# A change to a kernel

A Trainium2 kernel in raw Bass. Each change is traced through the code before it is run; then its result is given, and at the end why.

## The inputs

From the reference program:

~~~python
D_MODEL = 1024
BATCH = 1
SEQ = 256
DEPTH = 1
CHUNK = 64
N_MEM = 256
A_HEADS = 8
A_HEAD_DIM = 64
A_WIDTH = A_HEADS * A_HEAD_DIM
DECAY_LORA = 64
AAA_LORA = 64
GATE_LORA = 128
LNX_EPS = 64e-5
B_BLOCKS = 8
B_WIDTH = 512
B_BLOCK_DIM = B_WIDTH // B_BLOCKS
B_CONV = 4
LRU_C = 8.0
X_HEADS = 4
X_HEAD_DIM = D_MODEL // X_HEADS
D_FF = 2816
FFN_CONV = 3
NORM_EPS = 1e-6
RWKV_COLS = 3 * A_WIDTH + DECAY_LORA + AAA_LORA + GATE_LORA
P_IN = RWKV_COLS + 2 * B_WIDTH + 2 * D_MODEL
DEPTH_2 = 2
Q_BLOCK = 128
EPS = 1e-6
NEG_INF = -1e30
ROPE_THETA = 500000.0
RET_THETA = 10000.0
RET_HEADS = 4
RET_DK = 64
RET_DV = 128
MLA_HEADS = 8
MLA_Q_RANK = 256
MLA_KV_RANK = 128
MLA_NOPE = 64
MLA_ROPE = 32
MLA_DV = 64
DIFF_HEADS = 4
DIFF_HD = 64
DIFF_ROT = DIFF_HD // 4
N_BRANCH = 3
BRANCH_WIDTH = 512
CROSS_HEADS = 4
CROSS_HD = D_MODEL // CROSS_HEADS
IN_WIDTH = sum(IN_SPLITS)
_drawn_inputs = setup_inputs
def setup_inputs(seed=0):
    out = dict(first_inputs(seed))
    for name, value in second_inputs(seed + 1).items():
        if name != "x":
            out[name + "_2"] = value
    return out
def setup_inputs(seed=0):
    import zlib
    import numpy as np
    out = dict(_drawn_inputs(seed))
    spreads = {}
    factors = {'k_k': 7.45,
     'lnx_b': 3.18,
     'b_rg_a': 8.0,
     'b_rg_x': 8.0,
     'norm_x_g': 5.622,
     'norm_mem_g': 3.348,
     'ffn_conv_b': 2.949,
     'mla_q_norm_2': 8.0,
     'mla_kv_norm_2': 4.313,
     'diff_lambda_2': 5.016}
    for name, (base, spread) in spreads.items():
        noise = np.random.default_rng([zlib.crc32(name.encode()), seed]).standard_normal(out[name].shape)
        drawn = base * np.exp(spread * noise) if base else spread * noise
        out[name] = __import__('jax').numpy.asarray(drawn.astype(out[name].dtype))
    for name, factor in factors.items():
        out[name] = (out[name] * factor).astype(out[name].dtype)
    return out
~~~

## The kernel

This version passes the check below. Parts that the changes do not touch are left out, as marked.

~~~python
import math
from contextlib import ExitStack
import numpy as np
import concourse.bass as bass
from concourse import mybir
F32 = mybir.dt.float32
F32R = mybir.dt.float32r
I32 = mybir.dt.int32
ALU = mybir.AluOpType
ACT = mybir.ActivationFunctionType
AX = mybir.AxisListType
MUL, ADD, SUB, MAX, MIN = ALU.mult, ALU.add, ALU.subtract, ALU.max, ALU.min
T = 256
# ... lines 14 to 16 left out
SLACK, SIDE = 256, 64
# ... lines 18 to 25 left out
        self.sem, self.n, self.at, self.known = sem, 0, {}, False
# ... lines 27 to 32 left out
        self.at[name] = self.n
    def now(self):
        return self.sem, self.n
    def after(self, *name):
        return self.sem, self.at[name] if self.known else 1
# ... lines 38 to 44 left out
        self.order, self.held, self.inside, self.bank, self.former = list(range(len(self.tensors))), set(), {}, {}, {}
# ... lines 46 to 58 left out
    def of(self, *name):
        return self.tensors[self.bank[name]]
    def free(self, count, *name):
        self.ended.setdefault(name, {})[count] = count.now()
# ... lines 63 to 67 left out
    def wait_ge(self, sem, n):
        return self
# ... lines 70 to 95 left out
class Order:
    def __init__(self):
        self.steps, self.fill, self.aside, self.quiet, self.still = [], [], [], set(), False
    def put(self, *step):
        if self.still:
            self.quiet.add(len(self.steps))
        self.steps.append(step)
# ... lines 103 to 112 left out
    def filler(self, n=1):
        while n and self.fill:
            if not self.fill[0]:
                self.fill.pop(0)
                continue
            for step in self.fill[0].pop(0):
                if step[0] == "flush":
                    self.flush(step[1])
                elif step[0] in ("keys", "values", "gate2", "branch"):
                    self.work(*step)
                else:
                    self.put(*step)
            n -= 1
# ... lines 126 to 189 left out
def order():
# ... lines 191 to 263 left out
    def cross(p, s, mem=None):
        junction(p, s, 3)
        head("q", s)
        if s != "c":
# ... lines 268 to 273 stand in the diff
        def row(k):
            o.work("out_row", s, k)
        for n in (4, 5):
            o.work("q", s, n)
        o.put("q_out", s, 2)
        o.put("score", s, 0)
        o.work("q", s, 6)
        o.put("score", s, 1)
        o.work("q", s, 7)
        o.put("q_out", s, 3)
        if mem:
            prepare(mem, key_fillers)
        o.put("turn", s, 0)
        o.put("score", s, 2)
        o.put("turn", s, 1)
        o.put("attend", s, 0)
        o.side()
        o.put("score", s, 3)
        o.side()
        o.put("attend", s, 1)
        o.side()
        o.put("turn", s, 2)
        row(0)
        row(1)
        o.put("attend", s, 2)
        o.side()
        o.put("turn", s, 3)
        row(2)
        o.put("attend", s, 3)
        o.side()
        row(3)
        o.put("prow", "f" if s == "c" else ("b", s[1]))
    def ffn(p, s, behind, mid=()):
# ... lines 307 to 315 left out
        o.put("fin_out", s, 0)
        o.put("fin_out", s, 1)
        for n in range(4, 44):
            o.work("fin", s, n)
            if n % 2:
                if n % 4 == 3 and mid:
                    o.put(*mid.pop(0))
                o.put("fin_out", s, n // 2)
        o.put("fin_end", s)
# ... lines 325 to 353 left out
    for tb in range(2):
# ... lines 355 to 433 left out
    tile("py", 0)
    tile("py", 1)
    o.put("turned", 0)
    o.put("pairs", 0)
    tile("py", 2)
# ... lines 439 to 442 left out
    tile("py", 3)
# ... lines 444 to 588 left out
    for at, steps in enumerate(branches):
# ... lines 590 to 637 left out
        for at, half in blocks:
# ... lines 639 to 654 left out
    at = np.arange(T) // 64
# ... lines 656 to 677 left out
for _n, _w in VECS1 + VECS2:
    VEC_AT[_n] = sum(w for _, w in VEC_AT.values()), _w
NV = sum(w for _, w in VEC_AT.values())
# ... lines 681 to 698 left out
def key_width(qb):
    return 128 if qb == 0 else 256
class Memory:
    def __init__(self, nc, ctx):
        def kept(name, shape, dt=F32):
            return ctx.enter_context(nc.sbuf_tensor(name, shape, dt))
        self.cst = kept("cst", [128, NCST])
        self.vec = kept("vec", [128, NV])
        self.rcol = kept("rcol", [128, 4])
        self.st = kept("st", [128, 32])
        self.scr, self.gb, self.stay = kept("scr", [128, 8]), kept("gb", [128, 24]), kept("stay", [128, 14])
        self.rch = kept("rch", [128, 8])
        pad = -((nc.sbuf_base + 31) // 32 * 32) % 512
        if pad:
            kept("pad", [128, pad // 4])
        self.raw = kept("raw", [128, RAW, UT * 128])
        self.whi = kept("whi", [128, SPL, UT * 128], F32R)
# ... lines 716 to 722 stand in the diff
            kb += sum(SLACK for start in SPREAD if kb >= start) / 1024
            off = low + (int(kb * 1024) + 63) // 64 * 64 + lane
            size = 4
            for d in shape[1:]:
                size *= d
            assert off + size <= nc.sbuf_top, (name, off + size, nc.sbuf_top)
            return nc.alloc_sbuf_tensor_at(name, shape, dt, offset=off)
# ... lines 730 to 736 stand in the diff
        self.Yg, self.prow, self.Xn = at("Yg", 98.6, [128, 1024]), at("prow", 102.6, [128, 1024]), at("Xn", 106.6, [128, 2, 1024])
        self.row = at("row", 114.75, [128, 1024])
        self.HH_store, self.HL_store = (at(n, kb, [128, 22 * T + SLACK // 4], F32R) for n, kb in (("HH", 42.5), ("HL", 64.5)))
        self.GP = two("GP", 86.5, 2.04, [128, 2, T + 2])
        self.CV, self.UP = two("CV", 90.57, 2, half), two("UP", 94.57, 2, half)
# ... lines 742 to 745 left out
        self.MT = [two(f"MT{h}", 8 + 16 * h, 4, [128, 4, 4, 64]) for h in range(2)]
        self.AR = [at(f"AR{h}", kb, [128, 2, 2, 2, 128]) for h, kb in enumerate((82.1, 8))]
        self.TM = [at(f"TM{h}", kb, [128, 4, 2, 256]) for h, kb in enumerate((86.1, 12))]
        self.XT = [at(f"XT{h}", kb, [128, 8, 64]) for h, kb in enumerate((118.3, 20))]
        self.BT, self.KT = at("BT", 40, half), at("KT", 42, half)
        self.E1, self.E2, self.E3 = (at(f"E{i + 1}", 44 + 2 * i, half) for i in range(3))
        self.MO, self.YY, self.XX = two("MO", 50, 1, [128, 4, 64]), two("YY", 48, 1, [128, 4, 64]), at("XX", 44, [128, 8, 64])
        self.XAT, self.U, self.GV = at("XAT", 40, half), at("U", 42, [128, 2, 4, 64]), at("GV", 44, [128, 2, 4, 64])
        self.St = at("St", 46, [128, 2, 64])
        self.WC = two("WC", 52, 0.0625, [128, 2, 4])
        self.km, self.w8 = at("km", 52.25, [128, 4]), at("w8", 52.5, [128, 8, 4])
        self.msk = at("msk", 53, [128, NMSK - 1024])
        self.GG, self.BO, self.YA = two("GG", 58, 2, half, lane=SIDE - SLACK), two("BO", 62, 2, half, lane=SIDE - SLACK), two("YA", 66, 2, half)
        self.YH, self.YL = two("YH", 62, 2, half, F32R, SIDE - SLACK), two("YL", 58, 2, half, F32R, SIDE - SLACK)
# ... lines 760 to 762 left out
        self.WH, self.WL = at("WH", 108.3, half, F32R), at("WL", 110.3, half, F32R)
        self.sqw, self.scan, self.sqx = at("sqw", 112.3, four), at("scan", 116.3, [128, 512]), at("sqx", 118.3, four)
        self.XB, self.Ag, self.Xg, self.TH = (at(n, 94.2 + 4 * i, four) for i, n in enumerate(("XB", "Ag", "Xg", "TH")))
# ... lines 766 to 776 stand in the diff
        self.swapped = {"rq": at("RS", 16, four), "qa": at("QS", 20, [128, 1, T]), "mq": at("MS", 24, full8), "dq": at("DS", 32, full8)}
        self.QH, self.QL = at("QH", 8, [128, 3, T], F32R, SIDE), at("QL", 11, [128, 3, T], F32R, SIDE)
        self.rbq, self.rbk = at("rbq", 14, [128, T], lane=SIDE), at("rbk", 15, [128, T], lane=SIDE)
        self.GT = [[at(f"GT{n}{i}", 16 + 8 * n + 2 * i, half) for i in range(4)] for n in range(3)]
        self.DT, self.PR = at("DT", 98.6, [128, 4, 384]), two("PR", 104.6, 1.5, [128, 384])
        self.OR, self.lam = at("OR", 107.6, four), at("lam", 111.65, [128, 8])
        self.s4 = [at(f"s4{i}", 111.75 + i * 0.0625, [128, 8]) for i in range(4)]
        self.E, self.EE, self.PT = two("E", 112, 2, [128, 2, 256]), two("EE", 42.5, 2, [128, 2, 256]), two("PT", 94.5, 2, [128, 2, 256])
        self.BRH = [at(f"BRH{n}", kb, four, F32R, SIDE) for n, kb in enumerate((50.5, 8, 74.5))]
        self.BRL = [at(f"BRL{n}", kb + 4, four, F32R, SIDE) for n, kb in enumerate((50.5, 8, 74.5))]
        self.MG = at("MG", 82.5, full8)
# ... lines 788 to 794 left out
    def low(self, s):
        return self.begun(self.L_store, 8, BEGIN[s][1])
# ... lines 797 to 804 left out
    def att(self, s):
        return self.cross[s != "c"]
    def weights_of(self, n):
        return (self.E[0], self.EE[0], self.E[1], self.EE[1])[n % 4] if n < 8 else self.E[n % 2]
# ... lines 809 to 821 left out
def pair(bank):
    return bank[:, :].rearrange("p (a n) -> p a n", a=2)
# ... lines 824 to 831 left out
def tensor_program(e, m, c, banks, plan, started):
# ... lines 833 to 836 left out
        bank = banks.take(*name, hold=hold)
# ... lines 838 to 850 left out
    def plain(o, l, r, *names, start=True, stop=True):
        mm = e.matmul(o, l, r, start=start, stop=stop, skip_group_check=True)
        if names:
            mm.then_inc(*pe.done(*names))
# ... lines 855 to 869 left out
        bank = bank_for(*stage, n // 2, hold=True) if n % 2 == 0 and quarters[0] == 0 else banks.of(*stage, n // 2)
# ... lines 871 to 876 left out
    def moving(stage, s, spec, K, hs, ls, ready=None, quarters=(0, 4)):
        per = (K + 1) // 2
        col, part = s // per * 512, s % per
        for tb in range(2):
# ... lines 881 to 932 left out
    def out_row(s, k):
        K, name, layer, hs, ls, ready = outward(s)
# ... lines 935 to 943 left out
    def tail(s):
        K, name, layer, hs, ls, ready = outward(s)
        at = {}
        for tb in range(2):
# ... lines 948 to 970 left out
        bank = bank_for(*name)
# ... lines 972 to 975 left out
        bank = bank_for(*name)
# ... lines 977 to 980 left out
    def head(stage, part):
# ... lines 982 to 997 left out
        if part % 2 == 0:
            e.wait_ge(*dve.after("L", s, 1, part // 2))
# ... lines 1000 to 1030 left out
    def begin(s, u):
# ... lines 1032 to 1035 left out
        if u % 2 == 0:
            e.wait_ge(*dve.after("L", s, 0, u // 2))
        for k, i in wide_at[s, u]:
            wide_row(s, 0, k, i)
    def go_on(s, u):
        if u % 2 == 0:
            e.wait_ge(*dve.after("L", s, 1, u // 2))
        for k, i in wide_at[s, u]:
            wide_row(s, 1, k, i, *[("unit", i // UT)] * (k % 2))
    def hidden_turned(s):
        bank = bank_for("ht", s)
# ... lines 1047 to 1052 left out
    def keys(i, n, *quarters):
# ... lines 1054 to 1061 left out
    def values(i, s, *quarters):
# ... lines 1063 to 1076 left out
        bank = bank_for("kn", j)
# ... lines 1078 to 1083 left out
        name, rows, at, x = (("w_lora_up", 64, 0, 0), ("a_lora_up", 64, 64, 0), ("g_lora_up", 128, 0, 1))[n // 4]
# ... lines 1085 to 1093 left out
        bank = bank_for("bonus", hf)
# ... lines 1095 to 1154 left out
        bank = bank_for("gv", hf)
# ... lines 1156 to 1163 left out
    def solve(hf):
        TM, XT = m.TM[hf], m.XT[hf]
        two = [blocks(bank_for("xat", hf, par)) for par in range(2)]
# ... lines 1167 to 1175 left out
        bank = bank_for("u", hf)
# ... lines 1177 to 1181 left out
    def chunk(hf, n):
# ... lines 1183 to 1185 left out
        if n:
            two = [bank_for("us", hf, n, hh) for hh in range(2)]
# ... lines 1188 to 1196 left out
        for h in range(4):
            i, hh = h // 2, h % 2
            rows = slice(64 * hh, 64 * hh + 64)
            plain(b1[rows, 64 * i:64 * i + 64], St[rows, i, :], AR[rows, i, b, 1, 64 * par:64 * par + 64], *[("ys", hf, n)] * (h == 3))
        e.wait_ge(*dve.after("u", hf, n))
        if n < 3:
            bs = bank_for("ds", hf, n)
            for h in range(4):
                i, hh = h // 2, h % 2
                o = bs[64 * hh:64 * hh + 64, 64 * i:64 * i + 64]
                plain(o, TM[rows_t, 1, b, 64 * h:64 * h + 64], U[rows_t, b, h, :], stop=False)
                plain(o, TM[rows_t, 2, b, 64 * h:64 * h + 64], TM[rows_t, 3, b, 64 * h:64 * h + 64], *[("ds", hf, n)] * (h == 3),
                      start=False)
        for h in range(4):
# ... lines 1211 to 1213 left out
            plain(o, U[rows_t, b, h, :], MT[h // 2][rows_t, at, 1, :], stop=False)
            plain(o, TM[rows_t, 3, b, 64 * h:64 * h + 64], MT[h // 2][rows_t, at, 3, :],
# ... lines 1216 to 1226 left out
    def end(hf, p):
        if p > 2:
            return
        bank = bank_for("end", hf, p)
        if p == 0:
            e.wait_ge(*dve.after("ya", hf, 3))
            for q in range(2):
                plain(pair(bank)[:, q, :], C["bd"], m.YA[hf][:, q, :], *[("end", hf, 0)] * q)
            return
        e.wait_ge(*(act.after("sq1", hf) if p == 1 else dve.after("rc8", hf)))
        for tb in range(2):
            t = slice(128 * tb, 128 * tb + 128)
            for q in range(2):
                at = 4 * tb + 2 * q
                if p == 1:
                    plain(bank[:, at:at + 2], m.sq1[:, q, t], C["bd"][:, 0:128:64], *[("end", hf, p)] * (tb == q == 1))
                else:
                    mm = e.transpose(pair(bank)[:, q, t], m.rx[:, 64 * at:64 * at + 128], C["ident"])
# ... lines 1245 to 1254 left out
        name, layer = ("w_cq", 0) if s == "c" else ("cross_wq_2", s[1])
        half(("q", s), n, [full(name, layer, k, 128 * n) for k in range(8)], *split(s))
    def score(s, h):
# ... lines 1258 to 1268 stand in the diff
        e.wait_ge(*dve.after("weight", s, h))
        for qb in range(2):
            for kb in range(2):
                mm = e.transpose(pair(bank)[:, kb, 128 * qb:128 * qb + 128], t["E"][h % 2][:, qb, 128 * kb:128 * kb + 128], C["ident"])
# ... lines 1273 to 1286 stand in the diff
        name, layer = ffn_in(s)
        return full(name, layer, k, 128 * (n // 4 * 2 + n % 2) + 2816 * (n // 2 % 2))
    def fin(s, n):
# ... lines 1290 to 1296 left out
    def q_latent(l):
        bank = bank_for("q_latent", l)
        e.wait_ge(*act.after("qa_sq", l))
        plain(bank[:, 0:T], C["ones"], m.SQ[:, 0, :], stop=False)
        plain(bank[:, 0:T], C["ones"], m.SQ[:, 1, :], ("q_latent", l), start=False)
# ... lines 1302 to 1304 left out
    def mq(l, n):
        half(("mq", l), n, [(("mla_wq_b_2", l, 128 * k, 128, 96 * n, 96, 0, 0),) for k in range(2)],
             [m.QH[:, k, :] for k in range(2)], [m.QL[:, k, :] for k in range(2)], [dve.after("ql", l, k) for k in range(2)])
    def mk(l, n):
        half(("mk", l), n, [(("mla_wkv_b_2", l, 0, 128, 128 * n, 64, 0, 0),)], [m.QH[:, 2, :]], [m.QL[:, 2, :]],
             [dve.after("ql", l, 2)])
    def mv(l, s):
# ... lines 1312 to 1315 left out
        moving(("mv", l), s, spec, 1, [m.QH[:, 2, :]], [m.QL[:, 2, :]])
# ... lines 1317 to 1320 left out
    def lam(l, p):
        if p:
            bank = bank_for("lambda", l)
            e.wait_ge(*dve.after("lam", l, 0))
            plain(bank[:, 0:2], C["ones"], m.lam[:, 0:2], ("lambda", l))
    def ret_score(l, h):
        rows = slice(64 * (h % 2), 64 * (h % 2) + 64)
        qq, kk = m.RQ[rows, h // 2, :], m.RQ[rows, 2 + h // 2, :]
        bank = bank_for("ret_score", l, h)
        e.wait_ge(*dve.after("rope", l, "rq", 2))
        plain(bank[:, 0:256], kk[:, 0:128], qq)
        plain(bank[:, 256:384], kk[:, 128:256], qq[:, 128:256], ("ret_score", l, h))
    def ret_sum(l, h):
        PR = m.PR[h % 2]
        bank = bank_for("ret_sum", l, h)
# ... lines 1336 to 1338 left out
        plain(bank[:, 0:256], m.RV[:, 0, 128 * h:128 * h + 128], PR[:, 0:256], stop=False)
        plain(bank[:, 128:256], m.RV[:, 1, 128 * h:128 * h + 128], PR[:, 256:384], ("ret_sum", l, h), start=False)
# ... lines 1341 to 1345 left out
        bank = bank_for("mla_score", l, n)
        for qb in range(2):
# ... lines 1348 to 1362 left out
    def turned2(l, n):
        bank = bank_for("turned2", l, n)
        e.wait_ge(*dve.after("weight", l, n))
        E = m.weights_of(n)
        for qb in range(2):
# ... lines 1368 to 1370 left out
    def weighed(l, n):
        PT = m.PT[n % 2]
# ... lines 1373 to 1384 left out
        e.wait_ge(*act.after("pt", l, n))
# ... lines 1386 to 1388 left out
        bank = bank_for("head_sums", l, which, heads[0])
# ... lines 1390 to 1396 left out
        bank = bank_for("head_rows", l, which, j)
# ... lines 1398 to 1434 left out
def keys_of(s):
    return 0 if s == "c" else 2 + 2 * s[1]
def values_of(s):
    return keys_of(s) + 1
def vector_program(e, m, c, banks, started):
# ... lines 1440 to 1442 left out
    def remainders(upto):
        while split[0] < min(upto, NU):
# ... lines 1445 to 1447 left out
            e.tensor_tensor(m.wlo[:, n % SPL, :], r, h.bitcast(F32), SUB).then_inc(*c.lo.done(n))
            split[0] += 1
    def tt(o, a, b, op, *names):
        e.tensor_tensor(o, a, b, op).then_inc(*dve.done(*names))
# ... lines 1452 to 1456 left out
    def stt(o, a, s, b, op0, op1, *names):
        e.scalar_tensor_tensor(out=o, in0=a, scalar=s, in1=b, op0=op0, op1=op1).then_inc(*dve.done(*names))
    def copy(o, a, *names):
        e.tensor_copy(o, a).then_inc(*dve.done(*names))
# ... lines 1461 to 1466 left out
    def mem(i, p):
        MEM, mh, ml = m.mem(i)
        name, base = mem_of(i)[1]
        if p < 4:
            for t in (2 * p, 2 * p + 1):
                e.wait_ge(*act.after("mh", i, t))
                stt(ml[:, t, :], MEM[:, t, :], m.vc(name, base + t), mh[:, t, :].bitcast(F32), MUL, SUB, ("ml", i, t))
# ... lines 1474 to 1484 left out
        bank = banks.of("mem_rms", i)
# ... lines 1486 to 1488 left out
    def keys_out(i, p):
        bank = banks.of("keys", i, p)
        e.wait_ge(*pe.after("keys", i, 2 * p + 1))
        if p == 0:
            e.wait_ge(*dve.after("mem_rms", sums_of(i)))
        tt(m.K[:, 2 * p:2 * p + 2, :], pair(bank), bc(m.rbm[:, :], 2), MUL, ("keys", i))
        banks.free(dve, "keys", i, p)
    def mem_cols(i):
# ... lines 1497 to 1503 stand in the diff
        return t[:, tb, 512 * col:512 * col + 512]
    def jy(p, tb, col):
        bank = banks.of("o", p, tb, col)
# ... lines 1507 to 1517 left out
    def jx(p, tb):
        if p == "f":
# ... lines 1520 to 1524 left out
            for col in range(2):
                stt(columns(X, tb, col), columns(X, tb, col), m.per(XS, tb), m.row[:, 512 * col:512 * col + 512], MUL, MUL,
                    ("x", "n", tb, col))
        elif p in POST_ROW:
# ... lines 1529 to 1531 left out
            for col in range(2):
                stt(columns(X, tb, col), m.Yg[:, 512 * col:512 * col + 512], m.per(YS, tb), columns(X, tb, col), MUL, ADD,
                    ("x", p, tb, col))
    def jn(s, tb):
# ... lines 1536 to 1540 left out
        for col in range(2):
            stt(columns(m.Xn, tb, col), columns(X, tb, col), m.per(XS, tb), m.prow[:, 512 * col:512 * col + 512], MUL, MUL,
                ("xn", s, tb, col))
    def jh(s, tb, j):
        bank = banks.of("tx", s, tb, j)
        e.wait_ge(*act.after("h", s, tb, j))
        at = slice(4 * j, 4 * j + 4), slice(128 * tb, 128 * tb + 128)
        tt(m.low(s)[:, at[0], at[1]], four(bank), m.high(s)[:, at[0], at[1]].bitcast(F32), SUB, ("L", s, tb, j))
        banks.free(dve, "tx", s, tb, j)
    def mixed(n, o, *names):
        e.wait_ge(*act.after("moved", n))
        stt(o, m.RP[:, n, 1:T + 1], m.stay[:, n:n + 1], o, MUL, ADD, *names)
# ... lines 1553 to 1556 left out
    def lora():
# ... lines 1558 to 1560 left out
        tt(m.WL[:, :, :], m.sqw[:, 0:2, :], m.WH[:, :, :].bitcast(F32), SUB, ("lora",))
# ... lines 1562 to 1669 left out
        bank = banks.of("u", hf)
# ... lines 1671 to 1682 left out
        S = m.St[:, :, :]
# ... lines 1684 to 1722 left out
    def rglru(p):
# ... lines 1724 to 1757 left out
        elif 5 <= p < 9:
            n = p - 5
            e.wait_ge(*act.after("xb", n))
            for j in range(1, 4):
                stt(XB[:, n, :], PX[:, n, j:j + T], m.vc("conv_b_w", 4 * j + n), XB[:, n, :], MUL, ADD, ("xb", n))
                own()
        elif p == 12:
            e.wait_ge(*act.after("w_rg_x", 3))
            stt(f(Xg), f(Xg), 1.0, f(XB), ADD, MUL)
        elif p == 16:
            e.wait_ge(*act.after("squared"))
            stt(TH[:, :, :], PX[:, :, 0:T], 1.0, TH[:, :, :], ADD, MUL, ("th",))
# ... lines 1770 to 1782 left out
        elif p == 22:
            e.wait_ge(*act.after("zh"))
            tt(f(m.BL), f(Xg), f(m.BH).bitcast(F32), SUB, ("z",))
    def gated(g, bank, *names):
        stt(g, g, 1.0, pair(bank), ADD, MUL, *names)
# ... lines 1788 to 1792 left out
    def merge1(p):
        e.wait_ge(*act.after("gh", p))
        stt(m.low("mix")[:, 2 * p:2 * p + 2, :], m.G1[p][:, :, :], 0.5, m.high("mix")[:, 2 * p:2 * p + 2, :].bitcast(F32), MUL, SUB, ("gl", p))
    def branch_a_out(p):
        g = m.G1[p][:, :, :]
        if p:
            merge1(p - 1)
        e.wait_ge(*act.after("gate1", p))
        e.wait_ge(*pe.after("branch_a", 2 * p + 1))
        gated(g, banks.of("branch_a", p))
        banks.free(dve, "branch_a", p)
# ... lines 1804 to 1812 stand in the diff
            e.tensor_reduce(s[:, qb:qb + 1], bank[:, 256 * qb:256 * qb + w], AX.X, MAX).then_inc(*dve.done())
        own()
    def score(s, h):
        t = m.att(s)
        s4, E = t["s4"][h % 2], t["E"][h % 2]
        e.wait_ge(*pe.after("score", s, h))
        greatest(banks.of("score", s, h), s4, 1.0 / 16, False)
        ts(s4[:, 2:4], s4[:, 0:2], -1.0 / 16, None, MUL, None, ("max", s, h))
        e.wait_ge(*act.after("exp", s, h))
        recip(s4[:, 6:8], s4[:, 4:6])
        own()
        for qb in range(2):
            ts(E[:, qb, :], E[:, qb, :], s4[:, 6 + qb:7 + qb], None, MUL, None, ("weight", s, h))
    def attend(s, h):
        t = m.att(s)
        bank = banks.of("attend", s, h)
        e.wait_ge(*act.after("oh", s, h))
        tt(t["OL"][:, 2 * h:2 * h + 2, :], pair(bank), t["OH"][:, 2 * h:2 * h + 2, :].bitcast(F32), SUB, ("ol", s, h))
        banks.free(dve, "attend", s, h)
    def fin_rest(s, j):
        e.wait_ge(*act.after("hh", s, j))
        tt(m.hidden_low(s)[:, 2 * j:2 * j + 2, :], m.UP[j % 2][:, :, :], m.hidden_high(s)[:, 2 * j:2 * j + 2, :].bitcast(F32), SUB, ("hl", s, j))
    def fin_out(s, p):
        j, i = p // 2, p // 2 % 2
        if p % 2 == 0:
# ... lines 1838 to 1847 left out
            for q in range(2):
                ts(CV[:, q, :], GP[:, q, 0:T], m.vc("ffn_conv_w", 2 * j + q), m.vc("ffn_conv_b", 2 * j + q), MUL, ADD)
                for d in (1, 2):
                    own()
                    stt(CV[:, q, :], GP[:, q, d:d + T], m.vc("ffn_conv_w", 22 * d + 2 * j + q), CV[:, q, :], MUL, ADD, ("conv", s, j))
        else:
# ... lines 1854 to 1857 left out
            tt(m.UP[i][:, :, :], pair(banks.of("fin", s, p)), m.CV[i][:, :, :], MUL, ("up", s, j))
            banks.free(dve, "fin", s, p)
    def wide_out(s):
        for tb in range(2):
# ... lines 1862 to 1864 left out
    def hidden_turned(s):
        e.wait_ge(*act.after("hh", s, 0))
        tt(m.hidden_low(s)[:, 0:2, :], pair(banks.of("ht", s)), m.hidden_high(s)[:, 0:2, :].bitcast(F32), SUB, ("hl", s, 0))
        banks.free(dve, "ht", s)
    def fin_end(s):
        fin_rest(s, 10)
    def angles(p):
# ... lines 1872 to 1921 left out
    def qa_split(l):
        for t in range(3):
            g = m.vc("mla_q_norm_2", 2 * l + t) if t < 2 else m.vc("mla_kv_norm_2", l)
            e.wait_ge(*act.after("qh", l, t))
# ... lines 1926 to 1931 left out
        at = 0 if name == "qa" else i
        S = m.swapped[name][rows, at:at + w, :]
# ... lines 1934 to 1943 left out
        bank = banks.of("q_latent", l)
# ... lines 1945 to 1975 left out
        bank = banks.of("ret_score", l, h)
# ... lines 1977 to 1996 left out
    def mla_score(l, n):
        s4, E = m.s4[n % 4], m.weights_of(n)
# ... lines 1999 to 2003 left out
        for qb in range(2):
            w = key_width(qb)
            ts(E[:, qb, 0:w], E[:, qb, 0:w], s4[:, 6 + qb:7 + qb], None, MUL, None, ("weight", l, n))
    def dif_score(l, h):
# ... lines 2008 to 2016 left out
        for qb in range(2):
            w = key_width(qb)
            ee, E = m.EE[i][:, qb, 0:w], m.E[i][:, qb, 0:w]
# ... lines 2020 to 2022 left out
    def weighed(l, n):
        if n < 8:
            if n % 2:
                bank = banks.of("weighed", l, n // 2)
                e.wait_ge(*act.after("yh", l, 1, n // 2))
                tt(m.BRL[1][:, n // 2, :], bank[:, 0:256], m.BRH[1][:, n // 2, :].bitcast(F32), SUB, ("yl", l, 1, n // 2))
# ... lines 2029 to 2036 left out
    def split_head(l, n, j):
        e.wait_ge(*act.after("yh", l, n, j // 2))
        tt(m.BRL[n][:, j:j + 2, :], m.OR[:, j:j + 2, :], m.BRH[n][:, j:j + 2, :].bitcast(F32), SUB, ("yl", l, n, j // 2))
    def ret_norm(l, p):
        if p == 0:
            head_recip(l, 0, 0, 8)
        else:
# ... lines 2044 to 2046 left out
            tt(o, o, pair(banks.of("head_rows", l, 0, j)), MUL, ("hr", l, j))
# ... lines 2048 to 2050 left out
    def dif_norm(l, p):
# ... lines 2052 to 2056 left out
        else:
            e.wait_ge(*pe.after("head_rows", l, 2, j))
            stt(o, o, 1.0 - li, pair(banks.of("head_rows", l, 2, j)), MUL, MUL, ("dn", l, j))
            banks.free(dve, "head_rows", l, 2, j)
            split_head(l, 2, j)
    def branch_out(l, n, i):
        g = m.GT[n][i // 2][:, :, :]
        bank = banks.of("branch", l, n, i // 2)
# ... lines 2065 to 2067 left out
        if n == 1:
            stt(mg, g, 1.0, pair(bank), ADD, MUL, ("mg", l, i))
# ... lines 2070 to 2076 left out
    def merged(l, i):
        e.wait_ge(*act.after("mh2", l, i // 2))
        stt(m.low(("o", l))[:, i:i + 2, :], m.MG[:, i:i + 2, :], 0.5, m.high(("o", l))[:, i:i + 2, :].bitcast(F32), MUL, SUB, ("ml2", l, i // 2))
    run = {"first": first, "mem": mem, "jy": jy, "jx": jx, "jn": jn, "jh": jh, "mem_rms": mem_rms, "keys_out": keys_out, "mem_cols": mem_cols,
# ... lines 2081 to 2087 stand in the diff
           "ret_score": ret_score, "ret_sum": ret_sum, "mla_score": mla_score, "dif_score": dif_score, "weighed": weighed,
           "ret_norm": ret_norm, "ret_split": ret_split, "dif_norm": dif_norm, "branch_out": branch_out, "merged": merged}
    for n, (step, *a) in enumerate(STEPS):
        if step == "weights":
            remainders(started[a[1] if a[1:] else n] + a[0])
        elif n not in QUIET and (n and started[n] != started[n - 1] or step == "keys"):
# ... lines 2094 to 2096 left out
def scalar_program(e, m, c, banks, started):
# ... lines 2098 to 2100 left out
    def first_halves(upto):
        while split[0] < min(upto, NU):
# ... lines 2103 to 2106 left out
            e.activation(m.whi[:, n % SPL, :], m.raw[:, n % RAW, :], ACT.Copy).then_inc(*c.hi.done(n))
            split[0] += 1
    def do(o, a, f, *names, **kw):
        e.activation(o, a, f, **kw).then_inc(*act.done(*names))
# ... lines 2111 to 2119 left out
    def mem(i, p):
# ... lines 2121 to 2124 left out
        if p < 4:
            e.wait_ge(c.land["mem", i, p // 2], 16)
            for t in (2 * p, 2 * p + 1):
                do(mh[:, t, :], MEM[:, t, :], ACT.Copy, ("mh", i, t), scale=m.vc(name, base + t))
# ... lines 2129 to 2137 left out
    def root(name, divisor, bias=0, mult=1.0):
        bank = banks.of(*name)
        e.wait_ge(*pe.after(*name))
        do(bank[:, T:2 * T], bank[:, 0:T], ACT.Sqrt, name, bias=m.num(bias), scale=mult / divisor)
# ... lines 2142 to 2186 left out
        bank = banks.of("w1", p)
# ... lines 2188 to 2217 left out
        bank = banks.of("lora_up", p)
# ... lines 2219 to 2228 left out
        bank = banks.of(name, p)
# ... lines 2230 to 2237 left out
    def gate1_out(p):
        if p == 2:
            e.wait_ge(*pe.after("yu", 0, 3))
        bank = banks.of("gate1", p)
        e.wait_ge(*dve.after("gb"))
        e.wait_ge(*pe.after("gate1", 2 * p + 1))
        for q in range(2):
            do(m.G1[p][:, q, :], bank[:, q * T:(q + 1) * T], ACT.Tanh, ("gate1", p), bias=m.gb[:, 2 * p + q:2 * p + q + 1],
               scale=0.5)
# ... lines 2247 to 2294 left out
    def rglru(p):
# ... lines 2296 to 2303 left out
        elif 5 <= p < 9:
# ... lines 2305 to 2308 left out
            for k in (0, 1) if n == 0 else (n + 1,) if n < 3 else ():
                do(m.XB[:, k, :], m.PX[:, k, 0:T], ACT.Identity, ("xb", k), bias=m.vc("conv_b_b", k), scale=m.vc("conv_b_w", k))
            e.wait_ge(*dve.after("xb", n))
            do(m.BH[:, n, :], m.XB[:, n, :], ACT.Copy, ("xbh", n))
        elif p in (9, 10):
            name, dst = (("w_rg_a", Ag), ("w_rg_x", m.Xg))[p - 9]
            for n in (0, 2):
                bank = banks.of(name, n)
                e.wait_ge(*pe.after(name, n + 1))
                for q in range(2):
                    k = 16 + 4 * (p - 9) + n + q
                    do(dst[:, n + q, :], bank[:, q * T:(q + 1) * T], ACT.Tanh, (name, n + q), bias=m.gb[:, k:k + 1], scale=0.5)
                banks.free(act, name, n)
        elif 11 <= p < 15:
# ... lines 2323 to 2325 left out
            for n in (0, 1) if p % 2 else (2, 3):
                b = w[7][:, n:n + 1]
                if p < 13:
                    do(TH[:, n, :], Ag[:, n, :], ACT.Tanh, bias=b, scale=b)
                else:
                    do(Ag[:, n, :], Ag[:, n, :], ACT.Exp, bias=b, scale=b)
# ... lines 2332 to 2334 left out
        elif p == 17:
            e.wait_ge(*dve.after("th"))
            do(flat(TH[:, :, :]), flat(TH[:, :, :]), ACT.Sqrt, ("mult",), scale=-0.25)
# ... lines 2338 to 2340 left out
        elif p == 22:
            e.wait_ge(*dve.after("hy"))
            do(flat(m.BH[:, :, :]), flat(m.Xg[:, :, :]), ACT.Copy, ("zh",))
    def merge1(p):
        if p == 0:
            e.wait_ge(*pe.after("gate1", 15))
        e.wait_ge(*dve.after("g", p))
        do(m.high("mix")[:, 2 * p:2 * p + 2, :], m.G1[p][:, :, :], ACT.Copy, ("gh", p), scale=0.5)
    def branch_a_out(p):
        if p:
            merge1(p - 1)
    def score(s, h):
        t = m.att(s)
        bank, s4 = banks.of("score", s, h), t["s4"][h % 2]
        e.wait_ge(*dve.after("max", s, h))
        if h >= 2:
            e.wait_ge(*pe.after("turn", s, h - 2))
        for qb in range(2):
# ... lines 2359 to 2370 stand in the diff
    def values_out(i, p):
        for tb in range(2):
# ... lines 2373 to 2380 stand in the diff
            bank = pair(banks.of("fin", s, p))
            e.wait_ge(*pe.after("fin", s, 2 * p + 1))
            if s != "f":
# ... lines 2384 to 2393 left out
        else:
# ... lines 2395 to 2398 left out
            do(m.hidden_high(s)[:, 2 * j:2 * j + 2, :], m.UP[i][:, :, :], ACT.Copy, ("hh", s, j))
    def wide_out(s):
        for tb in range(2):
            e.wait_ge(*pe.after("wide", s, tb))
            do(m.CV[0][:, tb, :], banks.of("wide", s, tb)[:, 0:256], ACT.Silu, ("wide_cv", s, tb))
    def hidden_turned(s):
        e.wait_ge(*pe.after("ht", s))
        do(m.hidden_high(s)[:, 0:2, :], pair(banks.of("ht", s)), ACT.Copy, ("hh", s, 0))
    def angles(p):
        if p == 10:
            for n in range(3):
                e.wait_ge(*dve.after("angles", n))
# ... lines 2411 to 2413 left out
    def qa_split(l):
        for t in range(3):
            g = m.vc("mla_q_norm_2", 2 * l + t) if t < 2 else m.vc("mla_kv_norm_2", l)
            e.wait_ge(*dve.after("qa", l, t // 2))
            do(m.QH[:, t, :], m.QA[:, t, :], ACT.Copy, ("qh", l, t), scale=g)
        do(m.SQ[:, 0:3, :], m.QA[:, 0:3, :], ACT.Square, ("qa_sq", l))
        if l == 0:
            do(m.masked[:, 0:128], m.C["ind"], ACT.Copy)
            do(m.masked[:, 128:192], m.C["neg"][:, 64:128], ACT.Copy, ("masked",))
# ... lines 2423 to 2425 left out
    def mk_rope(l):
        e.wait_ge(*dve.after("rope", l, "qa", 3))
        do(m.MK[64:96, :, :], bc(m.QA[64:96, 3, :], 8), ACT.Copy, ("mk_rope", l))
    def columns_out(name, dst):
        def f(l):
            if name == "mv":
                e.wait_ge(*dve.after("k_cols", l))
            for tb in range(2):
                scale = m.rcol[:, 2 + tb:3 + tb] if name == "mv" else 1.0
                e.wait_ge(*pe.after(name, l, 0, tb))
                do(dst[:, tb, :], banks.of(name, l, 0, tb)[:, :], ACT.Copy, (name, l), scale=scale)
# ... lines 2437 to 2448 left out
        bank = banks.of(*name)
        e.wait_ge(*dve.after("max", *name))
        for qb in range(2):
# ... lines 2452 to 2459 left out
    def dif_score(l, h):
# ... lines 2461 to 2464 left out
        for j in range(2):
            softmax(("dif_score", l, h, j), (m.E, m.EE)[j][i], m.s4[2 * j + i], 0.125)
    def turned2(l, n):
        PT, v = m.PT[n % 2], pair(banks.of("turned2", l, n))
# ... lines 2469 to 2471 left out
        do(PT[:, 0, :], v[:, 0, :], ACT.Copy)
        do(PT[:, 1, 128:256], v[:, 1, 128:256], ACT.Copy, ("pt", l, n))
# ... lines 2474 to 2479 left out
    def weighed(l, n):
        if n >= 8:
            head_square(l, 2, n - 8)
        elif n % 2:
            e.wait_ge(*pe.after("weighed", l, n))
            do(m.BRH[1][:, n // 2, :], banks.of("weighed", l, n // 2)[:, 0:256], ACT.Copy, ("yh", l, 1, n // 2))
    def head_root(l, which, j, n):
        a = 2 * j
        e.wait_ge(*pe.after("head_sums", l, which, j))
        do(m.rch[:, a:a + n], banks.of("head_sums", l, which, j)[:, a:a + n], ACT.Sqrt, ("head_norm", l, which, j), bias=m.num(0),
           scale=1.0 / 128)
        banks.free(act, "head_sums", l, which, j)
    def split_head(l, n, j, *ready):
        e.wait_ge(*ready)
        do(m.BRH[n][:, j:j + 2, :], m.OR[:, j:j + 2, :], ACT.Copy, ("yh", l, n, j // 2))
# ... lines 2495 to 2507 left out
    def gate2_out(l, p):
# ... lines 2509 to 2511 left out
        do(m.GT[p // 4][p % 4][:, :, :], pair(banks.of("gate2", l, p)), ACT.Tanh, ("gate2", l, p), scale=0.5)
        banks.free(act, "gate2", l, p)
    def merged(l, i):
# ... lines 2515 to 2517 left out
        do(m.high(("o", l))[:, i:i + 2, :], m.MG[:, i:i + 2, :], ACT.Copy, ("mh2", l, i // 2), scale=0.5)
    run = {"first": first, "mem": mem, "mem_rms": lambda i: root(("mem_rms", i), 1024),
           "mem_cols": lambda i: root_cols(("mem_cols", i), 1024), "sqrt": lambda: table(ACT.Sqrt), "table": table_of, "jy": jy, "jx": jx, "jn": jn, "jh": jh,
           "w1_out": w1_out, "lora": lora, "kk": kk,
# ... lines 2522 to 2528 stand in the diff
           "rg_out": rg_out, "lambda": lam, "mla_score": mla_score, "dif_score": dif_score, "turned2": turned2,
           "ret_sum": ret_sum, "weighed": weighed, "ret_norm": ret_norm, "ret_split": ret_split, "dif_norm": dif_norm, "gate2_out": gate2_out, "merged": merged}
    for n, (step, *a) in enumerate(STEPS):
        if step == "weights":
            first_halves(started[a[1] if a[1:] else n] + a[0])
        elif n not in QUIET and (n and started[n] != started[n - 1] or step == "keys"):
# ... lines 2535 to 2537 left out
def pool_program(e, m, c):
    pe, act, dve, pool = c.pe, c.act, c.dve, c.pool
    X = m.X
    def tt(o, a, b, op, *names):
        e.tensor_tensor(o, a, b, op).then_inc(*pool.done(*names))
    def first():
        e.memset(m.scr[:, 7:8], 1.0).then_inc(*pool.done(("one",)))
    def zero():
        e.wait_ge(*dve.after("L", "x0", 1, 1))
# ... lines 2547 to 2561 left out
    def qa_split(l):
        e.wait_ge(*pe.after("keys", 2 + 2 * l, 7))
        e.memset(m.swapped["dq"][:, :, :], 0.0).then_inc(*pool.done(("zero_dq", l)))
    def rglru(p):
        if 5 <= p < 9:
            n = p - 5
            e.wait_ge(*act.after("xbh", n))
            tt(m.BL[:, n, :], m.XB[:, n, :], m.BH[:, n, :].bitcast(F32), SUB, ("xbl", n))
# ... lines 2570 to 2586 left out
def sync_program(e, m, c, ins, out, started):
# ... lines 2588 to 2634 left out
    def swap(l, name):
        e.wait_ge(*dve.after(name, l, {"qa": 1, "rq": 1, "mq": 3, "dq": 3}[name]))
        e.wait_ge(*pe.after("keys", 2 + 2 * l, 7))
# ... lines 2638 to 2640 left out
        for at, n in TURNED[name]:
# ... lines 2642 to 2654 left out
    def prow(s):
# ... lines 2656 to 2659 left out
        if FORMER.get(s, " ")[0] == "c" and s != "f":
            e.wait_ge(*pe.after("attend", FORMER[s], 3))
# ... lines 2662 to 2665 left out
        for tb in range(2):
# ... lines 2667 to 2699 left out
        banks = Banks(m.ps)
# ... lines 2701 to 2737 left out
def vectors(inputs):
    cols = []
# ... lines 2740 to 2776 left out
~~~

## The check

Each version is built for the chip and then run in the instruction-level simulator with its race detector on. The run must end, and the outputs must be finite and agree with the reference within bounds. A version can fail by a data race, a semaphore race, a deadlock, NaN or inf, wrong values, a read of memory that it has not written, or a refusal by the build. The simulator fills memory that was never written with NaN and refuses most reads of bytes that still belong to an earlier tile.

## Change 1, to the kernel above

~~~diff
--- before.py
+++ after.py
@@ -268,6 +268,9 @@
             o.put("row", s)
         o.put("q_out", s, 0)
         o.put("q_out", s, 1)
+        for p in range(4):
+            o.put("key_split", s, p)
+            o.filler(1)
         o.filler(10 ** 6)
         if mem:
             o.put("mem_load", mem)
@@ -716,7 +719,7 @@
         self.wlo = kept("wlo", [128, SPL, UT * 128], F32R)
         self.X = kept("X", [128, 2, 1024])
         self.H_store = kept("H", [128, 8 * T + SLACK // 4], F32R)
-        self.L_store = kept("L", [128, 8 * T + SLACK // 4], F32R)
+        self.L_store = kept("L", [128, 8 * T + SIDE // 4], F32R)
         self.ps = [ctx.enter_context(nc.psum_tensor(f"ps{i}", [128, 512], F32)) for i in range(8)]
         low = (nc.sbuf_base + 511) // 512 * 512
         def at(name, kb, shape, dt=F32, lane=0):
@@ -730,7 +733,8 @@
         def two(name, kb, step, shape, dt=F32, lane=0):
             return [at(f"{name}{i}", kb + step * i, shape, dt, lane) for i in range(2)]
         full8, half, four = [128, 8, T], [128, 2, T], [128, 4, T]
-        self.K, self.VV = at("K", 0, full8), at("VV", 8, [128, 2, 1024])
+        self.K, self.KL = at("K", 0, full8, lane=SIDE - SLACK), at("KL", 0, full8, F32R, SIDE - SLACK)
+        self.VV = at("VV", 8, [128, 2, 1024], F32R)
         self.mems = [[at("mem" + x, kb, full8), at("mh" + x, kb2, full8, F32R, lane), at("ml" + x, kb2 + 8, full8, F32R, lane)]
                      for x, kb, kb2, lane in (("a", 16, 24, SIDE), ("b", 98.6, 58.5, 0))]
         self.smm, self.rbm = at("smm", 40, [128, T]), at("rbm", 41, [128, T])
@@ -766,11 +770,14 @@
         self.BH, self.BL = at("BH", 110.25, four, F32R, SIDE), at("BL", 114.25, four, F32R, SIDE)
         self.sq1, self.rc8 = at("sq1", 118.3, half), two("rc8", 52.75, 0.0625, [128, 8])
         self.rx = at("rx", 120.3, [128, 512])
-        def cross(x, q, oh, e, s4):
-            return {"Q": at("Q" + x, q, full8), "OH": at("OH" + x, oh, full8, F32R), "OL": at("OL" + x, oh + 8, full8, F32R),
-                    "E": two("Ec" + x, e, 2, [128, 2, 256]), "PT": two("PTc" + x, e + 4, 2, [128, 2, 256]),
+        def cross(x, q, kh, vl, e, pt, s4):
+            return {"QH": at("QH" + x, q, full8, F32R), "QL": at("QL" + x, q + 8, full8, F32R),
+                    "OH": at("OH" + x, q, full8, F32R), "OL": at("OL" + x, q + 8, full8, F32R),
+                    "KH": at("KH" + x, kh, full8, F32R, SIDE), "VL": at("VL" + x, vl, [128, 2, 1024], F32R),
+                    "E": two("Ec" + x, e, 2, [128, 2, 256]),
+                    "PH": two("PHc" + x, pt, 2, [128, 2, 256], F32R, SIDE), "PL": two("PLc" + x, pt + 4, 2, [128, 2, 256], F32R, SIDE),
                     "s4": two("s4c" + x, s4, 0.0625, [128, 8])}
-        self.cross = [cross("a", 43, 60, 51, 59), cross("b", 50.5, 74.5, 98.6, 93)]
+        self.cross = [cross("a", 43, 76, 84.5, 60.5, 64.5, 59.5), cross("b", 42.5, 74.5, 83, 98.6, 91, 102.65)]
         self.QA, self.SQ, self.RQ, self.RV = at("QA", 42.5, four), at("SQ", 46.5, four), at("RQ", 50.5, four), at("RV", 54.5, [128, 2, 512])
         self.RG, self.DQ, self.DV = at("RG", 58.5, four), at("DQ", 62.5, full8), at("DV", 70.5, [128, 2, 512])
         self.MQ, self.MK, self.MV = at("MQ", 74.5, full8), at("MK", 82.5, full8), at("MV", 90.5, [128, 2, 512])
@@ -1258,11 +1265,14 @@
         t = m.att(s)
         bank = bank_for("score", s, h)
         e.wait_ge(*dve.after("q", s, h))
-        e.wait_ge(*dve.after("keys", keys_of(s)))
+        e.wait_ge(*dve.after("kl", s, h))
         for qb in range(2):
             for dt in range(2):
-                plain(bank[:, 256 * qb:256 * qb + 256], t["Q"][:, 2 * h + dt, 128 * qb:128 * qb + 128], m.K[:, 2 * h + dt, :],
-                      *[("score", s, h)] * (qb == 1 and dt == 1), start=dt == 0, stop=dt == 1)
+                i, o = 2 * h + dt, bank[:, 256 * qb:256 * qb + 256]
+                qh, ql = t["QH"][:, i, 128 * qb:128 * qb + 128], t["QL"][:, i, 128 * qb:128 * qb + 128]
+                plain(o, qh, t["KH"][:, i, :], start=dt == 0, stop=False)
+                plain(o, ql, t["KH"][:, i, :], start=False, stop=False)
+                plain(o, qh, m.KL[:, i, :], *[("score", s, h)] * (qb == 1 and dt == 1), start=False, stop=dt == 1)
     def turn(s, h):
         t = m.att(s)
         bank = bank_for("turn", s, h)
@@ -1273,14 +1283,17 @@
         mm.then_inc(*pe.done(("turn", s, h)))
     def attend(s, h):
         t = m.att(s)
-        PT = t["PT"][h % 2]
+        PH, PL = t["PH"][h % 2], t["PL"][h % 2]
         bank = bank_for("attend", s, h)
-        e.wait_ge(*act.after("values", values_of(s)))
-        e.wait_ge(*act.after("pt", s, h))
+        e.wait_ge(*dve.after("vl", values_of(s)))
+        e.wait_ge(*dve.after("pl", s, h))
         for dt in range(2):
             at, o = 256 * h + 128 * dt, bank[:, 256 * dt:256 * dt + 256]
-            plain(o, m.VV[:, 0, at:at + 128], PT[:, 0, :], stop=False)
-            plain(o, m.VV[:, 1, at:at + 128], PT[:, 1, :], *[("attend", s, h)] * dt, start=False)
+            for kb in range(2):
+                vh, vl = m.VV[:, kb, at:at + 128], t["VL"][:, kb, at:at + 128]
+                plain(o, vh, PH[:, kb, :], start=kb == 0, stop=False)
+                plain(o, vl, PH[:, kb, :], start=False, stop=False)
+                plain(o, vh, PL[:, kb, :], *[("attend", s, h)] * (dt and kb), start=False, stop=kb == 1)
     def ffn_in(s):
         return ("w_ffn_in", 0) if s == "f" else ({"a": "ffn1_w13_2", "b": "ffn2_w13_2"}[s[0]], s[1])
     def fin_spec(s, n, k):
@@ -1497,7 +1510,7 @@
         v = banks.of("mem_cols", i)[:, 0:4].rearrange("p (b c) -> p b c", c=2)
         e.wait_ge(*act.after("mem_cols", i))
         if i:
-            e.wait_ge(*act.after("values", 1))
+            e.wait_ge(*act.after("values", 1, 1, 1))
         recip(m.rcol[:, 0:2], v[:, :, 1], ("mem_cols", i))
         banks.free(dve, "mem_cols", i)
     def columns(t, tb, col):
@@ -1804,9 +1817,26 @@
         own()
         tt(g, g, m.G1[4 + p][:, :, :], ADD, ("g", p))
     def q_out(s, p):
-        e.wait_ge(*pe.after("q", s, 2 * p + 1))
-        copy(m.att(s)["Q"][:, 2 * p:2 * p + 2, :], pair(banks.of("q", s, p)), ("q", s, p))
+        t = m.att(s)
+        e.wait_ge(*act.after("qh", s, p))
+        tt(t["QL"][:, 2 * p:2 * p + 2, :], pair(banks.of("q", s, p)), t["QH"][:, 2 * p:2 * p + 2, :].bitcast(F32), SUB, ("q", s, p))
         banks.free(dve, "q", s, p)
+    def key_split(s, p):
+        K = m.K[:, 2 * p:2 * p + 2, :]
+        e.wait_ge(*act.after("kh", s, p))
+        tt(m.KL[:, 2 * p:2 * p + 2, :], K, m.att(s)["KH"][:, 2 * p:2 * p + 2, :].bitcast(F32), SUB, ("kl", s, p))
+    def values_out(i, p):
+        VL = m.att("c" if i == 1 else ("c", i // 2 - 1))["VL"]
+        for tb in range(2):
+            name, cols = ("values", i, 512 * p, tb), slice(512 * p, 512 * p + 512)
+            e.wait_ge(*act.after("values", i, p, tb))
+            stt(VL[:, tb, cols], banks.of(*name)[:, :], m.rcol[:, tb:tb + 1], m.VV[:, tb, cols].bitcast(F32), MUL, SUB, ("vl", i))
+            banks.free(dve, *name)
+    def turn(s, h):
+        t = m.att(s)
+        e.wait_ge(*act.after("ph", s, h))
+        tt(t["PL"][h % 2][:, :, :], pair(banks.of("turn", s, h)), t["PH"][h % 2][:, :, :].bitcast(F32), SUB, ("pl", s, h))
+        banks.free(dve, "turn", s, h)
     def greatest(bank, s, scale, causal):
         for qb in range(2):
             w = key_width(qb) if causal else 256
@@ -2081,7 +2111,8 @@
            "load1": load1, "lora": lora, "kk": kk, "kn": kn, "km": km, "inputs": inputs,
            "scaled": scaled, "pairs": pairs, "inverse": inverse, "gv": gv, "solve": solve, "chunk": chunk,
            "end": end, "rglru": rglru, "branch_b_out": branch_b_out, "branch_a_out": branch_a_out,
-           "branch_a_end": lambda: merge1(3), "q_out": q_out, "score": score, "attend": attend, "fin_out": fin_out, "wide_out": wide_out, "hidden_turned": hidden_turned, "fin_end": fin_end, "angles": angles,
+           "branch_a_end": lambda: merge1(3), "q_out": q_out, "key_split": key_split, "values_out": values_out, "turn": turn,
+           "score": score, "attend": attend, "fin_out": fin_out, "wide_out": wide_out, "hidden_turned": hidden_turned, "fin_end": fin_end, "angles": angles,
            "qa_out": copied("qa", m.QA), "qa_split": qa_split, "rq_out": copied("rq", m.RQ), "mq_out": mq_out,
            "dq_out": copied("dq", m.DQ),
            "rope": rope, "q_latent": q_latent, "k_latent": k_latent, "mk_out": mk_out, "lambda": lam,
@@ -2359,12 +2390,18 @@
             do(t["E"][h % 2][:, qb, :], bank[:, 256 * qb:256 * qb + 256], ACT.Exp, ("exp", s, h), bias=s4[:, 2 + qb:3 + qb],
                scale=1.0 / 16, accum_out=s4[:, 4 + qb:5 + qb])
         banks.free(act, "score", s, h)
+    def q_out(s, p):
+        e.wait_ge(*pe.after("q", s, 2 * p + 1))
+        do(m.att(s)["QH"][:, 2 * p:2 * p + 2, :], pair(banks.of("q", s, p)), ACT.Copy, ("qh", s, p))
+    def key_split(s, p):
+        if p == 0:
+            e.wait_ge(*dve.after("keys", keys_of(s)))
+        do(m.att(s)["KH"][:, 2 * p:2 * p + 2, :], m.K[:, 2 * p:2 * p + 2, :], ACT.Copy, ("kh", s, p))
     def turn(s, h):
         e.wait_ge(*pe.after("turn", s, h))
         if h >= 2:
             e.wait_ge(*pe.after("attend", s, h - 2))
-        do(m.att(s)["PT"][h % 2][:, :, :], pair(banks.of("turn", s, h)), ACT.Copy, ("pt", s, h))
-        banks.free(act, "turn", s, h)
+        do(m.att(s)["PH"][h % 2][:, :, :], pair(banks.of("turn", s, h)), ACT.Copy, ("ph", s, h))
     def attend(s, h):
         e.wait_ge(*pe.after("attend", s, h))
         do(m.att(s)["OH"][:, 2 * h:2 * h + 2, :], pair(banks.of("attend", s, h)), ACT.Copy, ("oh", s, h))
@@ -2373,8 +2410,7 @@
             name = ("values", i, 512 * p, tb)
             e.wait_ge(*pe.after(*name))
             e.wait_ge(*dve.after("mem_cols", sums_of(i)))
-            do(m.VV[:, tb, 512 * p:512 * p + 512], banks.of(*name)[:, :], ACT.Copy, ("values", i), scale=m.rcol[:, tb:tb + 1])
-            banks.free(act, *name)
+            do(m.VV[:, tb, 512 * p:512 * p + 512], banks.of(*name)[:, :], ACT.Copy, ("values", i, p, tb), scale=m.rcol[:, tb:tb + 1])
     def fin_out(s, p):
         j, i = p // 2, p // 2 % 2
         if p % 2 == 0:
@@ -2522,7 +2558,7 @@
            "kn": kn, "lora_out": lora_out, "px_out": px_out, "py_out": py_out, "gate1_out": gate1_out, "inputs": inputs, "scaled": scaled,
            "turned": turned, "inverse": inverse, "gv": gv, "solve": solve, "chunk": chunk, "end": end,
            "rglru": rglru, "branch_a_out": branch_a_out, "branch_a_end": lambda: merge1(3), "score": score,
-           "turn": turn, "attend": attend, "values_out": values_out,
+           "q_out": q_out, "key_split": key_split, "turn": turn, "attend": attend, "values_out": values_out,
            "fin_out": fin_out, "wide_out": wide_out, "hidden_turned": hidden_turned, "angles": angles, "qa_split": qa_split, "q_latent": lambda l: root(("q_latent", l), 256),
            "k_latent": k_latent, "mk_rope": mk_rope, "mv_out": columns_out("mv", m.MV),
            "rv_out": columns_out("rv", m.RV), "dv_out": columns_out("dv", m.DV),
~~~

### Trace

1. The hunks in order.
 - `cross` order: four `key_split` steps, each followed by `filler(1)`.
 - `L_store`: slack 256 B becomes 64 B.
 - `K` moves to lane -192, `KL` (F32R) is added at the same address, and `VV` becomes F32R.
 - `cross(...)` layout: `QH/QL` share addresses with `OH/OL`; `KH`, `VL`, `PH`, `PL` are new; most offsets are new.
 - PE `score` and `attend`: three products in place of one, with waits on `kl`, `vl`, `pl`.
 - DVE: `mem_cols` waits on `("values", 1, 1, 1)`; `q_out` subtracts; `key_split`, `values_out` and `turn` are new.
 - ACT: `q_out` and `key_split` are new; `turn` writes `PH`; `values_out` has finer names and no free.
 - Both `run` tables gain names.

2. L and K. Does K at lane -192 land on L? The pad line aligns `raw` to 512 bytes, and raw, whi, wlo and X are multiples of 512. H is 8192+256 bytes and L was the same, so `low` met the old end of L. L now ends 192 bytes earlier, at 320 modulo 512, and `low` rounds up to the same address. K starts at `low - 192`, exactly that end, if no entry of SPREAD is at 0. K closes on that arithmetic. Whether any `BEGIN[s][1]` exceeds 64 bytes is in left-out lines.

3. KL in place. `tt(m.KL[...], K, ...KH..., SUB)` reads and writes the same elements at the same address, in order. ACT `key_split` waits on `dve.after("keys", keys_of(s))` at p=0, reads K for KH and signals `kh`. DVE waits on `kh` for that p before overwriting that pair. ACT's read of pair p is therefore complete, and other pairs are untouched. The DVE read of its own earlier K write is ordered through ACT. `score` waits on `("kl", s, h)`, and ACT's KH precedes it. This closes for the printed order; where the key fillers stand relative to `key_split` is left out.

4. Query split. ACT waits on the second q of pair p and writes QH from PSUM; DVE waits on `qh`, reads the same bank, subtracts and frees it. No two engines read the bank together, so the PSUM collision of the Trainium skill's PSUM page is avoided. OH over QH: `attend(h)` writes OH pair h after the chain score h, exp, weight, turn h, pl, attend h. QH and QL pair h are dead by then. Closed by `e.wait_ge(*pe.after("attend", s, h))`.

5. PSUM groups in `score`. For qb=0, dt=0 the first product has start=True and the other five have start=False; qb=1 then starts on columns 256 to 511 of the same bank. That clears the written bits of the bank, but the qb=0 group has finished, so its data stays. In `attend`, dt=0 completes its six products before dt=1 starts. Both close. All fp32r operands are declared F32R and written by ACT or DVE through F32R views.

6. Values. ACT writes VV with the scale and DVE then computes `bank * rcol - VV`, waiting on `act.after("values", i, p, tb)`, and frees the bank. DVE's own `recip` into rcol is ordered through ACT's wait on `mem_cols`. In `mem_cols`, a later `recip` follows DVE's own reads in program order. The engine check closes. The times when VL's bytes (84.5 to 92.5, and 83 to 91) hold other live tiles depend on filler placement, which is left out.

7. Turn. ACT writes PH after `pe.after("turn")`, and from h=2 after attend h-2. DVE writes PL after `ph`, so its reuse is covered by the same wait. E reuse is covered by `pe.after("turn", s, h - 2)` in ACT `score`.

8. Layout of cross "a", in KB: QH 43–51, QL 51–59, s4 59.5–59.625, E 60.5–64.5, PH 64.5–68.5 and PL 68.5–72.5 with 64 bytes of lane, KH 76–84.06, VL 84.5–92.5. No overlap inside the set.

9. Layout of cross "b", `cross("b", 42.5, 74.5, 83, 98.6, 91, 102.65)`: QH 42.5–50.5, QL 50.5–58.5, KH 74.5–82.56, VL 83–91, PH0 91, PH1 93, PL0 95, PL1 97, E0 98.6, E1 100.6, s4 102.65. Each PL is 2*256*4 = 2048 bytes. Does PL1 end before E0? PL1 starts at 97*1024 + 64 = 99392 and ends at 101440. E0 starts at 98.6 KB: int gives 100966, rounded up to 64 is 100992. So 448 bytes overlap. Each SPREAD entry between 97 and 98.6 would push E0 by 256, so two entries there would be needed to separate them. SPREAD is left out. The printed tiles need an extra 64 bytes at several places, among them around 16 (`BRL1`/`GT`), 40 (`ml`/`smm`) and 82.5 (`BRL2`/`MG`). Nothing printed puts a laned tile near 98: UP1 ends at 98.57 and MV at 98.5. The overlap therefore stands on the printed lines.

10. What the overlap does. The step order is score 0, score 1, turn 0, score 2, turn 1, attend 0, score 3, attend 1, turn 2.
 - Score 2: ACT writes E0 with exp, DVE scales it and signals `weight 2`.
 - Turn 1: DVE then writes PL1, `t["PL"][h % 2]` with h=1. Its last 112 floats (kb=1, columns 144 to 255) fall on E0, qb=0, keys 0 to 111.
 - Turn 2: PE transposes E0 for head 2, whose first 112 keys of queries 0 to 127 now hold rounding remainders rather than softmax weights.

11. Is it a race? PL1's DVE write follows DVE's own `weight 2`, which waited on ACT's exp 2. PE `attend` 1 waits on `pl` 1 before PE reaches `turn` 2, so the read of E0 is ordered after the overwrite. At h=3, PL1 is written after `ph` 3, after `turn` 3 and hence after `turn` 2 has read E0. Every pair is ordered, so the race detector has nothing here, and both contents are finite and written. The two tensors are fixed allocations: the printed assert in `at` checks only the top of memory.

12. Remaining places. `prow` (102.6–106.6) now covers s4 of "b" instead of PT; its printed wait on `pe.after("attend", FORMER[s], 3)` stands after all uses of s4. Yg over E and PL1 is written from later output banks, after attend 3. Both close.

13. Weighing. The synchronisation closes wherever it is printed. The found fault is PL1 of cross "b" lying on the first 448 bytes of E0, in an order that replaces close to half of the weights of head 2 for 128 queries in each second-part cross attention. That should give finite, wrong outputs, with nothing flagged before the comparison. Unseen filler placement could produce a race over VL first, and two SPREAD entries just below 98.6 would remove the fault; both look less likely.

Verdict before the run: it gives wrong values (chance of passing: 14 in 100).

### Result

The version failed with a data race.

~~~text
RaceCondition: Single-core race (core 0)
WRITE(PLcb1_185) without proper synchronization with prior op WRITE(Ecb0_180) which is DVE instruction #1130, but this WRITE is only synchronized with DVE instructions through #1129.
Prior Instruction I-19506 : DVE TensorScalarPtr wait:S[done_dve]>=805 out=[dt.float32@Ecb0_180_set:[[512, 128], [1, 256]]] in=[dt.float32@Ecb0_180_set:[[512, 128], [1, 256]], dt.float32@s4cb0_186_set+6:[[8, 128], [1, 1]]] op0=AluOpType.mult reverse0=False op1=AluOpType.bypass reverse1=False apply_transpose=False is_tensor_scalar_addr=False is_scalar_tensor_tensor=False is_tensor_tensor_scan=False negate_second_output=False  update:S[done_dve]++1
Current Instruction I-19509 : DVE TensorTensor wait:S[done_act]>=530 out=[dt.float32r@PLcb1_185_set:[[512, 128], [1, 512]]] in=[dt.float32@ps7_set:[[512, 128], [1, 512]], dt.float32@PHcb1_183_set:[[512, 128], [1, 512]]] op=AluOpType.subtract  update:S[done_dve]++1
~~~

## Trying a fix

Step 9 found this overlap: `PLcb1_185` ends 448 bytes inside `Ecb0_180`. DVE I-19509 (turn 1) overwrites DVE #1130's scaled weights, synchronized only through #1129. Disjoint bytes are needed, as a wait would keep corrupted weights; cross "a" is already disjoint.

~~~diff
--- before.py
+++ after.py
@@ -778,5 +778,5 @@
                     "PH": two("PHc" + x, pt, 2, [128, 2, 256], F32R, SIDE), "PL": two("PLc" + x, pt + 4, 2, [128, 2, 256], F32R, SIDE),
                     "s4": two("s4c" + x, s4, 0.0625, [128, 8])}
-        self.cross = [cross("a", 43, 76, 84.5, 60.5, 64.5, 59.5), cross("b", 42.5, 74.5, 83, 98.6, 91, 102.65)]
+        self.cross = [cross("a", 43, 76, 84.5, 60.5, 64.5, 59.5), cross("b", 42.5, 74.5, 82.5625, 98.6, 90.5625, 102.65)]
         self.QA, self.SQ, self.RQ, self.RV = at("QA", 42.5, four), at("SQ", 46.5, four), at("RQ", 50.5, four), at("RV", 54.5, [128, 2, 512])
         self.RG, self.DQ, self.DV = at("RG", 58.5, four), at("DQ", 62.5, full8), at("DV", 70.5, [128, 2, 512])
~~~

Before SPREAD additions, KH ends and VL starts at 84544, VL ends at 92736 and PH0 starts at 92800. PL1 ends and E0 starts at 100992. SPREAD offsets never decrease, so they open no overlap. The margins are zero. VL newly covers 448 bytes below 83 KB, whose left-out lifetimes are likely over, since VL already covered neighbouring bytes of the same earlier tiles. A later ordering or value fault remains possible. Chance of passing: 80 in 100.

The patched version passed the check.

The pass agrees with the arithmetic that PL1 and E0 no longer share bytes; the patched version was not run on a chip. The patch cures the fault and keeps the whole change, giving up only the gap between KH and VL. "The margins are zero" is false at one border: VL ends at 92736 and PH0 starts at 92800. The lifetimes under VL's new 448 bytes were guessed from left-out lines; the pass bears that out only for this check.

## Why change 1 failed

The deciding rule comes from the message: queue order alone does not order two DVE writes to shared bytes. The wait in `turn` is on a PH copy that does not depend on the new weight. Before the change, E ended at 102.6 KB, where PT began, so no order was needed.

A chip would be harmed. If the writes land in program order, turn 2 transposes damaged weights; if they land reversed, attend 1 reads a damaged PL1. This follows from the code; not run on a chip.

The trace in hindsight. Step 9 found the right overlap, though its aside on `MV` is wrong: `MV` starts at 90.5 KB, holds 4096 bytes and ends at 94.5; the `PT` pair at 94.5 is what ends at 98.5. Step 11 went wrong: "PL1's DVE write follows DVE's own `weight 2`" was taken as order, and "the race detector has nothing here" followed from it. Program order on the DVE queue was treated as completion order. Step 13 repeated it in "The synchronisation closes wherever it is printed" and in expecting "nothing flagged before the comparison", so the verdict named wrong values instead of a race.

The printed code shows otherwise. `score` calls `own()` between `recip` and the `ts` that uses it, and `fin_out` calls it between dependent `stt` steps, so same-engine dependences get explicit waits. The Trainium skill's VectorE page also says that the DRAIN does not make a same-engine read-after-write safe. In `turn` the single wait, `act.after("ph", s, h)`, leads back for head 1 to turn 1 and the earlier weights, never to weight 2.

Step 6 closed the reuse of `rcol` on the same assumption, "in program order"; the patched version passed with those lines unchanged. The corruption in step 10 is sound if the writes land in program order, but the check stops at the unordered writes before any values are compared.

To carry over. Buffers whose overlapping parts are live at the same time need disjoint bytes, and a wait does not repair their overlap. When a relayout makes two buffers share bytes, also look for an ordering wait or an explicit drain between the DVE writes to them: program order on that queue does not satisfy this checker, so without either the overlap is reported as a race before any values are compared.
